# A change to a kernel

A Trainium2 kernel in Tile for eight cores. Each change is traced through the code before it is run; then its result is given, and at the end why.

## The inputs

From the reference program:

~~~python
D_MODEL = 1024
BATCH = 1
SEQ = 1024
DEPTH = 1
DSA_HEADS = D_MODEL // 128
DSA_HEAD_DIM = 64
DSA_LATENT = D_MODEL // 8
IDX_HEADS = 4
IDX_DIM = 32
TOPK_MAX = 256
DIFF_HEADS = D_MODEL // 256
DIFF_QK_DIM = 64
DIFF_V_DIM = 2 * DIFF_QK_DIM
DSA_OUT = DSA_HEADS * DSA_HEAD_DIM
DIFF_OUT = DIFF_HEADS * DIFF_V_DIM
MIX_WIDTH = DSA_OUT + DIFF_OUT
IN_SPLITS = (DSA_HEADS * DSA_HEAD_DIM,
             DSA_LATENT,
             IDX_HEADS * IDX_DIM,
             IDX_DIM,
             IDX_HEADS,
             DIFF_HEADS * 2 * DIFF_QK_DIM,
             DIFF_HEADS * 2 * DIFF_QK_DIM,
             DIFF_HEADS * DIFF_V_DIM)
IN_WIDTH = sum(IN_SPLITS)
Q_BLOCK = 128
N_GROUPS = 4
EXPERTS_PER_GROUP = 8
N_EXPERTS = N_GROUPS * EXPERTS_PER_GROUP
EXPERT_TOPK = 2
D_EXPERT = D_MODEL // 4
EPS = 1e-6
kernel_name = "hybrid_dsa_diffattn_hmoe_block"
_drawn_inputs = setup_float32
def setup_float32(seed: int = 0) -> dict:
    key = jax.random.key(0)
    ks = jax.random.split(key, 26)
    f32 = jnp.float32
    D = D_MODEL
    def nrm(k, shape, std):
        return jax.random.normal(k, shape, f32) * std
    def gain(k, shape):
        return 1.0 + 0.05 * jax.random.normal(k, shape, f32)
    return {
        "x": nrm(ks[0], (BATCH, SEQ, D), 1.0),
        "c": nrm(ks[1], (BATCH, D), 1.0),
        "w_ada": nrm(ks[2], (DEPTH, D, 6 * D), 0.5 * D ** -0.5),
        "b_ada": nrm(ks[3], (DEPTH, 6 * D), 0.02),
        "g_attn": gain(ks[4], (DEPTH, D)),
        "w_in": nrm(ks[5], (DEPTH, D, IN_WIDTH), D ** -0.5),
        "g_kv": gain(ks[6], (DEPTH, DSA_LATENT)),
        "w_uk": nrm(ks[7], (DEPTH, DSA_HEADS, DSA_LATENT, DSA_HEAD_DIM), DSA_LATENT ** -0.5),
        "w_uv": nrm(ks[8], (DEPTH, DSA_HEADS, DSA_LATENT, DSA_HEAD_DIM), DSA_LATENT ** -0.5),
        "lam_q1": nrm(ks[9], (DEPTH, DIFF_QK_DIM), 0.1),
        "lam_k1": nrm(ks[10], (DEPTH, DIFF_QK_DIM), 0.1),
        "lam_q2": nrm(ks[11], (DEPTH, DIFF_QK_DIM), 0.1),
        "lam_k2": nrm(ks[12], (DEPTH, DIFF_QK_DIM), 0.1),
        "g_sub": gain(ks[13], (DEPTH, DIFF_V_DIM)),
        "w_out": nrm(ks[14], (DEPTH, MIX_WIDTH, D), MIX_WIDTH ** -0.5),
        "g_moe": gain(ks[15], (DEPTH, D)),
        "w_group": nrm(ks[16], (DEPTH, D, N_GROUPS), D ** -0.5),
        "b_group": nrm(ks[17], (DEPTH, N_GROUPS), 0.01),
        "w_router": nrm(ks[18], (DEPTH, D, N_EXPERTS), D ** -0.5),
        "b_router": nrm(ks[19], (DEPTH, N_EXPERTS), 0.01),
        "w_gate": nrm(ks[20], (DEPTH, N_EXPERTS, D, D_EXPERT), D ** -0.5),
        "w_up": nrm(ks[21], (DEPTH, N_EXPERTS, D, D_EXPERT), D ** -0.5),
        "w_down": nrm(ks[22], (DEPTH, N_EXPERTS, D_EXPERT, D), D_EXPERT ** -0.5),
        "g_final": gain(ks[23], (D,)),
    }
def setup_float32(seed=0):
    import zlib
    import numpy as np
    out = dict(_drawn_inputs(seed))
    spreads = {}
    factors = {'g_kv': 7.386,
     'lam_q1': 8.0,
     'lam_k1': 8.0,
     'lam_k2': 43.744,
     'g_sub': 5.134,
     'g_moe': 3.457,
     'b_group': 8.0,
     'b_router': 8.0,
     'lam_q2': 8.0}
    for name, (base, spread) in spreads.items():
        noise = np.random.default_rng([zlib.crc32(name.encode()), seed]).standard_normal(out[name].shape)
        drawn = base * np.exp(spread * noise) if base else spread * noise
        out[name] = __import__('jax').numpy.asarray(drawn.astype(out[name].dtype))
    for name, factor in factors.items():
        out[name] = (out[name] * factor).astype(out[name].dtype)
    return out
def setup_inputs():
    return {k: jnp.asarray(v).astype(jnp.bfloat16) for k, v in setup_float32(0).items()}
~~~

## The kernel

This version passes the check below. Parts that the changes do not touch are left out, as marked.

~~~python
import ml_dtypes
import numpy as np
import concourse.bass as bass
import concourse.tile as tile
from concourse import mybir
from concourse.kernels.custom_comms.mesh import (
    tile_mesh_allgather_device,
    tile_mesh_alltoall_device,
)
F32 = mybir.dt.float32
BF = mybir.dt.bfloat16
F16 = mybir.dt.float16
I32 = mybir.dt.int32
ALU = mybir.AluOpType
AF = mybir.ActivationFunctionType
AX = mybir.AxisListType
GROUPS = [list(range(8))]
EPS = 1e-6
NB = 14
NC_ = 9
NEG = -1e30
def input_shard_spec():
    t = ("core_a", "core_b", "hbm")
    return {
        "c": (None, t),
        "w_ada": (None, t, None),
    }
def dbg(tc, name, ap):
    pass
def kernel(tc, ins, outs):
    nc = tc.nc
    V, S, T, G = nc.vector, nc.scalar, nc.tensor, nc.gpsimd
    out = outs[0]
    pid = nc.sync.partition_id()
# ... lines 35 to 38 left out
    c_kt = nc.inline_tensor(np.ascontiguousarray(kt), name="cst_ktok")
# ... lines 40 to 58 left out
    moe_w = tc.tile_pool(name="moew", bufs=1)
    const = tc.tile_pool(name="const", bufs=1)
    psA = tc.tile_pool(name="psA", bufs=2, space=bass.MemoryType.PSUM)
    psB = tc.tile_pool(name="psB", bufs=4, space=bass.MemoryType.PSUM)
    dr = tc.tile_pool(name="dr", bufs=1, space=bass.MemoryType.DRAM)
    with moe_w as mw, const as cp, psA as pa, psB as pb, dr as dp:
        def big():
            return pa.tile([128, 1024], F32, name="big")
        def one(dt=F32, n=512):
            return pb.tile([128, n], dt, name="one")
        with tc.tile_pool(name="att", bufs=1) as ap_, tc.tile_pool(name="wk", bufs=2) as wk:
            kg_cm = tc.tile_pool(name="kg", bufs=1, side="right")
            kg = kg_cm.__enter__()
            prj_cm = tc.tile_pool(name="prj", bufs=1)
            pj = prj_cm.__enter__()
            ct = cp.tile([128, 1], BF, name="ct")
            nc.sync.dma_start(ct[:], ins["c"][:, :].rearrange("o p -> p o"))
            x = cp.tile([128, 1024], BF, name="x")
# ... lines 77 to 79 left out
            cst = cp.tile([128, 660], F32, name="cst")
# ... lines 81 to 83 left out
            vecs = cp.tile([66, 128], BF, name="vecs")
# ... lines 85 to 89 left out
            ktok = ap_.tile([128, 1024], F16, name="ktok")
            wg = mw.tile([128, 4, 8, 512], BF, name="wg")
            wd = mw.tile([128, 4, 2, 1024], BF, name="wd")
# ... lines 93 to 95 left out
            w_in = pj.tile([128, 8, 2340], BF, name="w_in")
            wsrc = ins["w_in"][0].rearrange("(k p) c -> p k c", p=128)
            nc.sync.dma_start(w_in[:, :, 512:804], wsrc[:, :, 512:804])
            qtok = cp.tile([128, 1], F32, name="qtok")
            nc.sync.dma_start(qtok[:], c_qtok[bass.ds(pid, 1), :].rearrange("o p -> p o"))
            alk = ap_.tile([128, 4096], BF, name="alk")
            G.memset(alk[:], 0.0)
            nc.scalar.dma_start(alk[0:40, :], c_al[:, :])
            ones32 = cp.tile([128, 128], F32, name="ones32")
            V.memset(ones32[:], 1.0)
            onesb = cp.tile([128, 128], BF, name="onesb")
            V.memset(onesb[:], 1.0)
            ones16 = cp.tile([128, 128], F16, name="ones16")
            V.memset(ones16[:], 1.0)
            zero16 = cp.tile([128, 128], F16, name="zero16")
            V.memset(zero16[:], 0.0)
            identb = cp.tile([128, 128], BF, name="identb")
            V.tensor_copy(identb[:], ident)
            ident16 = cp.tile([128, 128], F16, name="ident16")
            V.tensor_copy(ident16[:], ident)
            trib = cp.tile([128, 128], BF, name="trib")
            V.tensor_copy(trib[:], cst[:, 128:256])
            ident4 = ap_.tile([128, 4, 128], BF, name="ident4")
            V.tensor_copy(ident4[:], identb[:].unsqueeze(1).to_broadcast([128, 4, 128]))
            def rstd_of(src, name):
                junk = (pj if name == "a" else a2).tile([128, 1024], BF if name == "a" else F32, name="junk")
                ss = wk.tile([128, 1], F32, name="ss_" + name)
                S.activation(junk[:], src, AF.Square, accum_out=ss[:])
                r = wk.tile([128, 1], F32, name="rs_" + name)
                V.tensor_scalar(r[:], ss[:], 1.0 / 1024, EPS, ALU.mult, ALU.add)
                S.sqrt(r[:], r[:]); V.reciprocal(r[:], r[:])
                return r
            r1 = rstd_of(x[:], "a")
            xn = pj.tile([128, 1024], F32, name="xn")
            V.tensor_scalar(xn[:], x[:], r1[:], None, ALU.mult)
            pt = big()
            for j in range(8):
                T.transpose(pt[:, 128 * j : 128 * (j + 1)], xn[:, 128 * j : 128 * (j + 1)], ident)
            ctf = wk.tile([128, 4], F32, name="ctf")
            S.activation(ctf[:, 0:1], ct[:], AF.Exp, scale=-1.0)
            V.tensor_scalar(ctf[:, 1:2], ctf[:, 0:1], 1.0, None, ALU.add)
            V.reciprocal(ctf[:, 2:3], ctf[:, 1:2])
            V.tensor_tensor(ctf[:, 3:4], ctf[:, 2:3], ct[:], ALU.mult)
            c2 = wk.tile([128, 2], BF, name="c2")
            V.tensor_copy(c2[:, 0:1], ctf[:, 3:4])
            V.tensor_tensor(c2[:, 1:2], ctf[:, 3:4], c2[:, 0:1], ALU.subtract)
            pm = one()
            for j in range(48):
                T.matmul(pm[:, 2 * j : 2 * j + 2], wa[:, 128 * j : 128 * (j + 1)], c2[:], start=True, stop=True)
            modp = wk.tile([128, 48], F32, name="modp")
            V.tensor_reduce(modp[:], pm[:, 0:96].rearrange("p (j t) -> p j t", t=2), AX.X, ALU.add)
            modg = ap_.tile([128, 8, 48], F32, name="modg")
            tile_mesh_allgather_device(tc, modg[:], modp[:], "R p f -> S p R f", replica_groups=GROUPS)
            pv = pb.tile([128, 66], BF, name="one")
            T.transpose(pv[:], vecs[:], identb[0:66, 0:66])
            vT = cp.tile([128, 66], F32, name="vT")
            V.tensor_copy(vT[:], pv[:])
            mod0 = wk.tile([128, 48], F32, name="mod0")
            V.tensor_reduce(mod0[:], modg[:].rearrange("p r j -> p j r"), AX.X, ALU.add)
            mod = cp.tile([128, 48], F32, name="mod")
            V.tensor_tensor(mod[:], mod0[:], vT[:, 0:48], ALU.add)
            A1 = cp.tile([128, 8], F32, name="A1")
            V.scalar_tensor_tensor(A1[:], mod[:, 8:16], 1.0, vT[:, 48:56], ALU.add, ALU.mult)
            A2 = cp.tile([128, 8], F32, name="A2")
            V.scalar_tensor_tensor(A2[:], mod[:, 32:40], 1.0, vT[:, 56:64], ALU.add, ALU.mult)
            gs08 = cp.tile([128, 1], F32, name="gs08")
            V.tensor_scalar(gs08[:], vT[:, 65:66], 0.8, None, ALU.mult)
            def rows(col0, name):
                t = cp.tile([128, 1024], F32, name=name)
                pr = big()
                for j in range(8):
                    dg = wk.tile([128, 128], F32, name="dg")
                    G.tensor_scalar(dg[:], ident, mod[:, col0 + j : col0 + j + 1], None, ALU.mult)
                    T.matmul(pr[:, 128 * j : 128 * (j + 1)], ones32[:], dg[:], start=True, stop=True)
                S.copy(t[:], pr[:])
                return t
            for i, (a, b) in enumerate(((1316, 1828), (1828, 2340), (0, 512), (804, 1316))):
                V.tensor_copy(w_in[:, 0, a : a + 1], mod[:, i : i + 1])
                nc.sync.dma_start(w_in[:, :, a:b], wsrc[:, :, a:b])
            hT = pj.tile([128, 8, 128], F32, name="hT")
            h16 = pj.tile([128, 2, 8, 128], F16, name="h16")
            for j in range(8):
                pj_ = pt[:, 128 * j : 128 * (j + 1)]
                S.activation(
                    h16[:, 0, j, :], pj_, AF.Identity, bias=mod[:, j : j + 1], scale=A1[:, j : j + 1]
                )
                V.tensor_scalar(hT[:, j, :], pj_, A1[:, j : j + 1], mod[:, j : j + 1], ALU.mult, ALU.add)
                if j % 4 == 3:
                    V.tensor_tensor(
                        h16[:, 1, j - 3 : j + 1], hT[:, j - 3 : j + 1], h16[:, 0, j - 3 : j + 1], ALU.subtract
                    )
            dbg(tc, "hT", hT[:])
            def projT(dst, cols):
                n = 0
                for k in range(8):
                    for t in range(2):
                        T.matmul(dst, cols(k), h16[:, t, k, :], start=(n == 0), stop=(n == 15))
                        n += 1
            def split(hi, lo, src):
                S.copy(hi, src)
                V.tensor_tensor(lo, src, hi, ALU.subtract)
            wik4 = pj.tile([128, 8, 4, 32], BF, name="wik4")
            V.tensor_copy(wik4[:], w_in[:, :, 768:800].unsqueeze(2).to_broadcast([128, 8, 4, 32]))
            wiq4 = pj.tile([128, 4, 8, 4, 32], BF, name="wiq4")
            for h in range(4):
                V.tensor_copy(
                    wiq4[:, h], w_in[:, :, 640 + 32 * h : 672 + 32 * h].unsqueeze(2).to_broadcast([128, 8, 4, 32])
                )
            sb1 = kg.tile([128, 384], F16, name="sb1")
            p = one()
            projT(p[:, 0:128], lambda k: wik4[:, k].rearrange("p a b -> p (a b)"))
            S.copy(sb1[:, 0:128], p[:, 0:128])
            for g in (32, 96):
                V.tensor_tensor(sb1[g : g + 32, 0:128], p[g : g + 32, 0:128], sb1[g : g + 32, 0:128], ALU.subtract)
            p = one()
            projT(p[:, 0:128], lambda k: w_in[:, k, 512:640])
            sq = wk.tile([128, 128], F32, name="sq")
            S.square(sq[:], p[:, 0:128])
            p2 = one()
            T.matmul(p2[:, 0:128], ones32[:], sq[:], start=True, stop=True)
            rl = wk.tile([128, 128], F32, name="rl")
            V.tensor_scalar(rl[:], p2[:, 0:128], 1.0 / 128, EPS, ALU.mult, ALU.add)
            S.sqrt(rl[:], rl[:])
            V.reciprocal(rl[:], rl[:])
            dl = wk.tile([128, 128], F32, name="dl")
            V.scalar_tensor_tensor(dl[:], p[:, 0:128], vT[:, 64:65], rl[:], ALU.mult, ALU.mult)
            split(sb1[:, 128:256], sb1[:, 256:384], dl[:])
            K1 = kg.tile([128, 8, 384], F16, name="K1")
            tile_mesh_allgather_device(tc, K1[:], sb1[:], "R p f -> S p R f", replica_groups=GROUPS)
            sb2 = kg.tile([128, 8, 128], F16, name="sb2")
            for f in range(8):
                p = one()
                projT(p[:, 0:128], lambda k: w_in[:, k, 1316 + 128 * f : 1444 + 128 * f])
                S.copy(sb2[:, f, :], p[:, 0:128])
            K2 = kg.tile([128, 8, 1024], F16, name="K2")
            tile_mesh_allgather_device(
                tc, K2[:], sb2[:].rearrange("p a b -> p (a b)"), "R p f -> S p R f", replica_groups=GROUPS
            )
            V.tensor_copy(wg[:, 0, 0, 0:1], sb1[:, 0:1])
            w_uk = ap_.tile([128, 8, 64], BF, name="w_uk")
            nc.sync.dma_start(w_uk[:], ins["w_uk"][0].rearrange("h c d -> c h d"))
            w_uv = ap_.tile([128, 8, 64], BF, name="w_uv")
            nc.sync.dma_start(w_uv[:], ins["w_uv"][0].rearrange("h c d -> c h d"))
            lamv = ap_.tile([128, 4, 64], BF, name="lamv")
            for i, n in enumerate(("lam_q1", "lam_k1", "lam_q2", "lam_k2")):
                nc.sync.dma_start(lamv[:, i, :], ins[n][0].partition_broadcast(128))
            gfin = cp.tile([128, 1024], BF, name="gfin")
            nc.sync.dma_start(gfin[:], ins["g_final"][:].partition_broadcast(128))
            rb = cp.tile([128, 36], BF, name="rb")
            nc.sync.dma_start(rb[:, 0:4], ins["b_group"][0].partition_broadcast(128))
            nc.sync.dma_start(rb[:, 4:36], ins["b_router"][0].partition_broadcast(128))
            wrb = cp.tile([128, 8, 36], BF, name="wrb")
            nc.sync.dma_start(wrb[:, :, 0:4], ins["w_group"][0].rearrange("(k p) c -> p k c", p=128))
            nc.sync.dma_start(wrb[:, :, 4:36], ins["w_router"][0].rearrange("(k p) c -> p k c", p=128))
            nc.sync.dma_start(ktok[:], c_kt[:, :])
            for e in range(4):
                for dst, n in ((wg[:, e, :, 0:256], "w_gate"), (wg[:, e, :, 256:512], "w_up"), (wd[:, e], "w_down")):
                    src = ins[n][0].rearrange("(g s) (k p) c -> p g s k c", s=8, p=128)
                    nc.sync.dma_start(dst, src[:, e, bass.ds(pid, 1), :, :].rearrange("p o k c -> p (o k) c"))
            iqS = ap_.tile([128, 4, 128], F16, name="iqS")
            for h in range(4):
                p = one()
                projT(p[:, 0:128], lambda k: wiq4[:, h, k].rearrange("p a b -> p (a b)"))
                S.copy(iqS[:, h], p[:, 0:128])
                V.tensor_tensor(iqS[64:128, h], p[64:128, 0:128], iqS[64:128, h], ALU.subtract)
            iw = ap_.tile([128, 4], F32, name="iw")
            p = one()
            n = 0
            for k in range(8):
                for t in range(2):
                    T.matmul(p[:, 0:4], h16[:, t, k, :], w_in[:, k, 800:804], start=(n == 0), stop=(n == 15))
                    n += 1
            V.tensor_scalar(iw[:], p[:, 0:4], 0.5 * 32.0**-0.5, None, ALU.mult)
            dq16 = ap_.tile([128, 2, 4, 128], F16, name="dq16")
            fq16 = ap_.tile([128, 4, 128], F16, name="fq16")
            for f in range(4):
                p = one()
                projT(p[:, 0:128], lambda k: w_in[:, k, 128 * f : 128 * (f + 1)])
                split(dq16[:, 0, f], dq16[:, 1, f], p[:, 0:128])
            for f in range(4):
                p = one()
                projT(p[:, 0:128], lambda k: w_in[:, k, 804 + 128 * f : 932 + 128 * f])
                S.copy(fq16[:, f], p[:, 0:128])
            ukT = ap_.tile([128, 4, 128], BF, name="ukT")
            pu = pb.tile([128, 512], BF, name="one")
            for f in range(4):
                T.transpose(
                    pu[:, 128 * f : 128 * (f + 1)], w_uk[:, 2 * f : 2 * f + 2, :].rearrange("p a b -> p (a b)"), identb[:]
                )
            V.tensor_copy(ukT[:].rearrange("p a b -> p (a b)"), pu[:])
            qa = ap_.tile([128, 2, 8, 128], F16, name="qa")
            pq = big()
            for h in range(8):
                b0 = 64 * (h % 2)
                for t in range(2):
                    T.matmul(
                        pq[:, 512 * (h % 2) + 128 * (h // 2) : 512 * (h % 2) + 128 * (h // 2) + 128],
                        ukT[b0 : b0 + 64, h // 2, :],
                        dq16[b0 : b0 + 64, t, h // 2, :],
                        start=(t == 0),
                        stop=(t == 1),
# ... lines 297 to 299 left out
            at2_cm = tc.tile_pool(name="at2", bufs=1)
            a2 = at2_cm.__enter__()
            wr = cp.tile([128, 8, 36], F32, name="wr")
            G.tensor_copy(wr[:], wrb[:])
            zt_ = a2.tile([128, 2048], BF, name="oln")
            G.memset(zt_[:, 0:1024], 0.0)
            ga = rows(16, "ga")
            gm = rows(40, "gm")
            lamt = wk.tile([128, 2, 64], F32, name="lamt")
            V.tensor_tensor(lamt[:], lamv[:, 0:4:2, :], lamv[:, 1:4:2, :], ALU.mult)
            lams = wk.tile([128, 2], F32, name="lams")
            V.tensor_reduce(lams[:], lamt[:], AX.X, ALU.add)
            lame = wk.tile([128, 2], F32, name="lame")
            S.activation(lame[:], lams[:], AF.Exp)
            nlam = cp.tile([128, 1], F32, name="nlam")
            V.tensor_tensor(nlam[:], lame[:, 1:2], lame[:, 0:1], ALU.subtract)
            V.tensor_scalar(nlam[:], nlam[:], -(0.8 - 0.6), None, ALU.add)
            yb = dp.tile([1024, 1024], BF, name="yb")
            for r in range(8):
                nc.sync.dma_start(yb[128 * r : 128 * r + 128, :], zt_[:, 0:1024])
            cbb = a2.tile([128, 1024], BF, name="cbb")
            V.tensor_scalar(cbb[:], ktok[:], qtok[:], NEG, ALU.is_gt, ALU.mult)
            c16 = a2.tile([128, 1024], F16, name="c16")
            V.tensor_scalar(c16[:], ktok[:], qtok[:], -30000.0, ALU.is_gt, ALU.mult)
            kz = a2.tile([128, 1024], F16, name="kz")
            G.tensor_scalar(kz[:], ktok[:], -1.0 / 2048, None, ALU.mult)
            IN = a2.tile([128, 1024], F16, name="IN")
            V.tensor_copy(IN[:].rearrange("c (p r) -> c p r", r=8), K1[:, :, 0:128].rearrange("c r p -> c p r"))
            sc = a2.tile([128, 1024], F32, name="sc")
            for h in range(4):
                p = big()
                for f in range(2):
                    T.matmul(
                        p[:, 512 * f : 512 * (f + 1)], iqS[:, h, :], IN[:, 512 * f : 512 * (f + 1)], start=True, stop=True
                    )
                rel = a2.tile([128, 1024], F32, name="junk")
                S.activation(rel[:], p[:], AF.Relu)
                if h == 0:
                    V.tensor_scalar(sc[:], rel[:], iw[:, 0:1], None, ALU.mult)
                else:
                    V.scalar_tensor_tensor(sc[:], rel[:], iw[:, h : h + 1], sc[:], ALU.mult, ALU.add)
            dbg(tc, "sc", sc[:])
            D = wk.tile([128, 1], F32, name="D")
            V.tensor_reduce(D[:], sc[:], AX.X, ALU.max, apply_absolute_value=True)
            V.tensor_scalar(D[:], D[:], 1e-20, None, ALU.max)
            rD = wk.tile([128, 1], F32, name="rD")
            V.reciprocal(rD[:], D[:])
            sg = a2.tile([128, 1024], F16, name="IN")
            S.sign(sg[:], sc[:])
            sgc = a2.tile([128, 1024], F16, name="sgc")
            G.tensor_tensor(sgc[:], sg[:], c16[:], ALU.add)
            zt = a2.tile([128, 1024], F32, name="zt")
            V.scalar_tensor_tensor(zt[:], sc[:], 0.0, kz[:], ALU.is_equal, ALU.mult)
            V.tensor_tensor(zt[:], zt[:], sgc[:], ALU.add)
            V.scalar_tensor_tensor(sc[:], sc[:], rD[:], zt[:], ALU.mult, ALU.add)
            s16 = a2.tile([128, 1024], F16, name="c16")
            S.copy(s16[:], sc[:])
            th = wk.tile([128, 1], F32, name="th")
            V.memset(th[:], 0.0)
            cnt = wk.tile([128, 1], F32, name="cnt")
            gg = wk.tile([128, 1], F32, name="gg")
            cj = a2.tile([128, 1024], F16, name="cj")
# ... lines 362 to 367 left out
            hi = wk.tile([128, 1], F32, name="hi")
            lo = wk.tile([128, 1], F32, name="lo")
# ... lines 370 to 372 left out
            wn = a2.tile([128, 1024], F32, name="zt")
            V.tensor_scalar(wn[:], sc[:], hi[:], -1e31, ALU.is_ge, ALU.mult)
            V.tensor_tensor(wn[:], wn[:], sc[:], ALU.add)
            t8 = wk.tile([128, 8], F32, name="t8")
            V.max(t8[:], wn[:])
            jj = wk.tile([128, 1], F32, name="jj")
            V.tensor_scalar(jj[:], cnt[:], -1.0, 255.0, ALU.mult, ALU.add)
            oh = wk.tile([128, 8], F32, name="oh")
            V.tensor_scalar(oh[:], cst[:, 521:529], jj[:], None, ALU.is_equal)
            V.tensor_tensor(oh[:], oh[:], t8[:], ALU.mult)
            thr = wk.tile([128, 1], F32, name="thr")
# ... lines 384 to 387 left out
            mneg = a2.tile([128, 1024], BF, name="sgc")
            V.tensor_scalar(mneg[:], sc[:], thr[:], NEG, ALU.is_lt, ALU.mult)
            dbg(tc, "mneg", mneg[:])
            oT = ap_.tile([128, 2, 8, 128], F16, name="oT")
            Vn = a2.tile([128, 2, 8, 128], F16, name="Vn")
            Fv = a2.tile([128, 8, 4, 128], F16, name="Fv")
            def chunk(t, lo_, kc):
                return t[:, :, lo_ + 16 * kc : lo_ + 16 * kc + 16].rearrange("c r p -> c p r")
            KN = a2.tile([128, 2, 1024], F16, name="KN")
            FN = a2.tile([128, 4, 1024], F16, name="FN")
# ... lines 398 to 407 left out
            for t in range(2):
                pz = pb.tile([128, 8, 128], F16, name="one")
# ... lines 410 to 412 left out
            for h in range(4):
                fvn = wk.tile([128, 1024], F16, name="fvn")
# ... lines 415 to 418 left out
                pz = pb.tile([128, 8, 128], F16, name="one")
# ... lines 420 to 423 left out
            wo_cm = tc.tile_pool(name="wo", bufs=1, side="right")
            wo = wo_cm.__enter__()
            w_out = wo.tile([128, 8, 1024], BF, name="w_out")
            nc.sync.dma_start(w_out[:], ins["w_out"][0].rearrange("(k p) c -> p k c", p=128))
            def attention(kind):
                dsa = kind == 0
                mask = mneg if dsa else cbb
                M = wk.tile([128, 8], F32, name="M")
# ... lines 432 to 449 left out
                Mn = wk.tile([128, 40], BF, name="Mn")
                G.memset(Mn[:, 0:32], 0.0)
                V.tensor_scalar(Mn[:, 32:40], M[:], -1.0, None, ALU.mult)
                pz = pb.tile([40, 128], BF, name="one")
                T.transpose(pz[:], Mn[:], identb[:])
                R0 = 1024 + 1024 * kind
                R = alk[:, R0 : R0 + 1024].rearrange("p (h q) -> p h q", h=8)
# ... lines 457 to 462 left out
                oln = a2.tile([128, 8, 128], F32, name="oln")
                o2 = [one(), one()]
                d2 = [one(), one()]
                for kc in range(8):
# ... lines 467 to 498 left out
                    pT = wk.tile([128, 8 * n], F16, name="pT")
# ... lines 500 to 524 left out
                    if kc % 2:
                        for g in range(2):
                            qs = slice(q0 - 16, q0 + 16)
                            rd = wo.tile([128, 4, 32], F32, name="rd%d" % g)
# ... lines 529 to 535 left out
                if dsa:
                    ol = a2.tile([128, 2, 1024], F16, name="hT")
# ... lines 538 to 553 left out
                else:
                    ov = oln[:].rearrange("e (m h) q -> e m h q", h=4, m=2)
                    av = wo.tile([128, 4, 128], F32, name="av")
                    V.scalar_tensor_tensor(av[:], ov[:, 1], nlam[:], ov[:, 0], ALU.mult, ALU.add)
                    sqd = wo.tile([128, 512], F32, name="sqd")
# ... lines 559 to 561 left out
                    rs = wo.tile([128, 512], F32, name="rs")
# ... lines 563 to 565 left out
                    on = wo.tile([128, 512], F32, name="on")
# ... lines 567 to 573 left out
            attention(0)
            dbg(tc, "oT", oT[:].rearrange("p a b c -> p (a b c)"))
            po = big()
            n = 0
            for k in range(8):
                for t in range(2):
                    for f in range(2):
                        T.matmul(
                            po[:, 512 * f : 512 * f + 512],
                            oT[:, t, k, :],
                            w_out[:, k, 512 * f : 512 * f + 512],
                            start=(k == 0 and t == 0),
                            stop=(k == 7 and t == 1),
                        )
            x2 = cp.tile([128, 1024], F32, name="x2")
            V.tensor_tensor(x2[:], po[:], ga[:], ALU.mult)
            V.tensor_tensor(x2[:], x2[:], x[:], ALU.add)
            dbg(tc, "x2", x2[:])
            r2 = rstd_of(x2[:], "b")
            xn2 = a2.tile([128, 1024], F32, name="xn")
            V.tensor_scalar(xn2[:], x2[:], r2[:], None, ALU.mult)
            pt = big()
            for j in range(8):
                T.transpose(pt[:, 128 * j : 128 * (j + 1)], xn2[:, 128 * j : 128 * (j + 1)], ident)
            h2T = a2.tile([128, 8, 128], F32, name="hT")
            for j in range(8):
                V.tensor_scalar(
                    h2T[:, j, :],
                    pt[:, 128 * j : 128 * (j + 1)],
                    A2[:, j : j + 1],
                    mod[:, 24 + j : 25 + j],
                    ALU.mult,
                    ALU.add,
                )
            h2Tb = a2.tile([128, 8, 128], BF, name="h2Tb")
            S.copy(h2Tb[:], h2T[:])
            pl = one()
            for k in range(8):
                T.matmul(pl[:, 0:36], h2T[:, k, :], wr[:, k, :], start=(k == 0), stop=(k == 7))
            ph = pb.tile([128, 1024], BF, name="one")
            for k in range(8):
                T.transpose(ph[:, 128 * k : 128 * k + 128], h2Tb[:, k, :], identb[:])
            h2b = cp.tile([128, 1024], BF, name="h2b")
            V.tensor_copy(h2b[:], ph[:])
            h2d = dp.tile([1024, 1024], BF, name="h2d")
            tile_mesh_allgather_device(tc, h2d[:], h2b[:], "R p d -> S (R p) d", replica_groups=GROUPS)
            lg = wk.tile([128, 36], F32, name="lg")
            V.tensor_tensor(lg[:], pl[:, 0:36], rb[:], ALU.add)
            dbg(tc, "lg", lg[:])
            gmx = wk.tile([128, 4], F32, name="gmx")
            V.tensor_reduce(gmx[:, 0:1], lg[:, 0:4], AX.X, ALU.max)
            V.tensor_scalar(gmx[:, 1:2], gmx[:, 0:1], -1.0, None, ALU.mult)
            ge4 = wk.tile([128, 4], F32, name="ge4")
# ... lines 627 to 629 left out
            gn = wk.tile([128, 4], F32, name="gn")
            V.tensor_scalar(gn[:], lg[:, 0:4], gmx[:, 0:1], NEG, ALU.is_lt, ALU.mult)
            em = wk.tile([128, 4, 8], F32, name="em")
# ... lines 633 to 639 left out
            e8 = wk.tile([128, 8], F32, name="e8")
            V.max(e8[:], emf)
            dv = wk.tile([128, 4], F32, name="dv")
# ... lines 643 to 646 left out
            w12 = cp.tile([128, 2], F32, name="w12")
            V.tensor_tensor(w12[:, 0:1], dv[:, 3:4], gmx[:, 3:4], ALU.mult)
            V.tensor_tensor(w12[:, 1:2], w12[:, 0:1], dv[:, 1:2], ALU.mult)
            i8 = wk.tile([128, 8], mybir.dt.uint32, name="i8")
            V.max_index(i8[:], e8[:], emf)
            i8f = wk.tile([128, 2], F32, name="i8f")
            V.tensor_copy(i8f[:], i8[:, 0:2])
            gt = wk.tile([128, 32], F32, name="gt")
            V.tensor_scalar(gt[:], iot[:, 0:32], i8f[:, 0:1], None, ALU.is_equal)
            V.scalar_tensor_tensor(gt[:], iot[:, 0:32], i8f[:, 1:2], gt[:], ALU.is_equal, ALU.add)
            gts = wk.tile([128, 8, 4], F32, name="gts")
            V.tensor_copy(gts[:], gt[:].rearrange("p (g s) -> p s g", s=8))
            dbg(tc, "gt", gt[:])
            ge = cp.tile([128, 8, 4], F32, name="ge")
            s7 = wk.tile([128, 2], mybir.dt.uint32, name="s7")
            V.tensor_scalar(s7[:], i8[:, 0:2], 7, None, ALU.bitwise_and)
            yix = cp.tile([128, 2], I32, name="yix")
# ... lines 664 to 667 left out
        with tc.tile_pool(name="moe", bufs=1) as mo, tc.tile_pool(name="mk", bufs=2) as mk:
            gef = ge[:].rearrange("p r e -> p (r e)")
            mb = mo.tile([128, 32], BF, name="mb")
# ... lines 671 to 674 left out
            tokid = mo.tile([128, 8], F16, name="tokid")
            V.tensor_copy(tokid[:], cst[:, 513:521])
            tot = mo.tile([128, 9, 4], F32, name="tot")
# ... lines 678 to 680 left out
            rank = mo.tile([128, 32], F32, name="rank")
            V.tensor_tensor(rank[:], pp[:, 0:32], tot[:, 0:8, :].rearrange("p r e -> p (r e)"), ALU.add)
            def slots(name, off):
                s4 = mo.tile([128, 8, 4], F32, name=name + "4")
                V.tensor_tensor(
                    s4[:],
                    rank[:].rearrange("p (r e) -> p r e", e=4),
                    off.unsqueeze(1).to_broadcast([128, 8, 4]),
                    ALU.add,
                )
                V.tensor_tensor(s4[:], s4[:], ge[:], ALU.mult)
                s1 = mo.tile([128, 8], F32, name=name)
                V.tensor_reduce(s1[:], s4[:], AX.X, ALU.add)
                return s1
            lt = mo.tile([128, 32], F32, name="lt")
            V.scalar_tensor_tensor(lt[:], rank[:], 127.5, gef, ALU.is_lt, ALU.mult)
            first = mo.tile([128, 8], F32, name="first")
            V.tensor_reduce(first[:], lt[:].rearrange("p (r e) -> p r e", e=4), AX.X, ALU.add)
            any_ = mo.tile([128, 8], F32, name="any_")
            V.tensor_reduce(any_[:], ge[:], AX.X, ALU.add)
            sl1 = slots("sl1", cst[:, 545:549])
            nf = mo.tile([128, 8], F32, name="nf")
            V.tensor_scalar(nf[:], first[:], -30000.0, 30000.0, ALU.mult, ALU.add)
            V.tensor_tensor(sl1[:], sl1[:], nf[:], ALU.add)
            io16 = mo.tile([128, 512], F16, name="io16")
            V.tensor_copy(io16[:, 0:256], iot)
            V.tensor_scalar(io16[:, 256:512], iot, 256.0, None, ALU.add)
            def perm(slot, w):
                PM = mk.tile([128, 8, w], F16, name="PM")
# ... lines 710 to 722 left out
                tk = mk.tile([128, nb], F32, name="tk")
                V.tensor_scalar(tk[:], pi[:, 0:nb], -1.0, 0.0, ALU.add, ALU.max)
                ti = mk.tile([128, nb], I32, name="ti")
# ... lines 726 to 728 left out
                to = mk.tile([128, nb], I32, name="to")
                V.tensor_scalar(to[:], tk[:], -1.0, None, ALU.add)
                return ti, to
            def gather(ti, nb):
                xs = []
                for e in range(nb):
                    xe = mk.tile([128, 1024], BF, name="xe%d" % e)
                    G.indirect_dma_start(
                        out=xe[:],
                        out_offset=None,
                        in_=h2d[:],
                        in_offset=bass.IndirectOffsetOnAxis(ap=ti[:, e : e + 1], axis=0),
                    )
                    xs.append(xe)
                return xs
            def ffn(xs, to, c0, gw, dw):
                nb = len(xs)
                n = 128 * nb
                xT = mk.tile([128, 8, n], BF, name="xT")
                for b in range(nb):
                    px = pb.tile([128, 8, 128], BF, name="one")
# ... lines 750 to 753 left out
                hid = mk.tile([128, 2, n], BF, name="hid")
                for f in range(2):
# ... lines 756 to 759 left out
                    sg_ = mk.tile([128, n], F32, name="sg_")
                    S.activation(sg_[:], pg[:, 0:n], AF.Silu)
                    V.tensor_tensor(hid[:, f], sg_[:], pu_[:, 0:n], ALU.mult)
                for b in range(nb):
# ... lines 764 to 773 left out
                    ye = mk.tile([128, 1024], BF, name="ye")
# ... lines 775 to 786 left out
            tl = mo.tile([128, 4, 4], F32, name="tl")
# ... lines 788 to 793 left out
            cum = mo.tile([128, 5], F32, name="cum")
            V.memset(cum[:, 0:1], 0.0)
            nt = mo.tile([128, 4], F32, name="nt")
# ... lines 797 to 799 left out
            nit = mo.tile([128, 1], I32, name="nit")
            V.tensor_copy(nit[:], cum[:, 4:5])
            cb = mo.tile([128, 4], F32, name="cb")
# ... lines 803 to 816 left out
            with tc.For_i(0, n_it) as _i:
                ee = mk.tile([128, 2], F32, name="ee")
                le = mk.tile([128, 4], F32, name="le")
                V.tensor_scalar(le[:], cum[:, 1:5], 0.5, None, ALU.is_lt)
                V.tensor_reduce(ee[:, 0:1], le[:], AX.X, ALU.add)
                ei = mk.tile([128, 1], I32, name="ei")
# ... lines 823 to 835 left out
            yr = dp.tile([1024, 1024], BF, name="yr")
# ... lines 837 to 839 left out
            yy = mo.tile([128, 2, 1024], BF, name="yy")
# ... lines 841 to 847 left out
            ys = mo.tile([128, 1024], F32, name="ys")
            V.tensor_scalar(ys[:], yy[:, 0, :], w12[:, 0:1], None, ALU.mult)
            V.scalar_tensor_tensor(ys[:], yy[:, 1, :], w12[:, 1:2], ys[:], ALU.mult, ALU.add)
            x3 = mo.tile([128, 1024], F32, name="x3")
            V.tensor_tensor(x3[:], ys[:], gm[:], ALU.mult)
            V.tensor_tensor(x3[:], x3[:], x2[:], ALU.add)
            junk = mo.tile([128, 1024], F32, name="junk3")
            ss = mo.tile([128, 2], F32, name="ss3")
# ... lines 856 to 858 left out
            ob = mo.tile([128, 1024], BF, name="ob")
            V.scalar_tensor_tensor(ob[:], x3[:], ss[:, 1:2], gfin[:], ALU.mult, ALU.mult)
            oe = mo.tile([128, 8, 1024], BF, name="oe")
# ... lines 862 to 864 left out
~~~

## The check

Each version is built for the chip and then run in the instruction-level simulator with its race detector on. The run must end, and the outputs must be finite and agree with the reference within bounds. A version can fail by a data race, a semaphore race, a deadlock, NaN or inf, wrong values, a read of memory that it has not written, or a refusal by the build. The simulator fills memory that was never written with NaN and refuses most reads of bytes that still belong to an earlier tile. Tile gives a tile its slot at its first write; tiles of one tag take their slots in the order in which the code first writes them, while other ready work may be reordered; a deadlock over slots is found when the kernel is built.

## Change 1, to the kernel above

~~~diff
--- before.py
+++ after.py
@@ -118,7 +118,7 @@
             ident4 = ap_.tile([128, 4, 128], BF, name="ident4")
             V.tensor_copy(ident4[:], identb[:].unsqueeze(1).to_broadcast([128, 4, 128]))
             def rstd_of(src, name):
-                junk = (pj if name == "a" else a2).tile([128, 1024], BF if name == "a" else F32, name="junk")
+                junk = (ap_ if name == "a" else a2).tile([128, 1024], F16 if name == "a" else F32, name="IN" if name == "a" else "junk")
                 ss = wk.tile([128, 1], F32, name="ss_" + name)
                 S.activation(junk[:], src, AF.Square, accum_out=ss[:])
                 r = wk.tile([128, 1], F32, name="rs_" + name)
@@ -126,11 +126,11 @@
                 S.sqrt(r[:], r[:]); V.reciprocal(r[:], r[:])
                 return r
             r1 = rstd_of(x[:], "a")
-            xn = pj.tile([128, 1024], F32, name="xn")
-            V.tensor_scalar(xn[:], x[:], r1[:], None, ALU.mult)
+            xn = pj.tile([128, 8, 128], F32, name="xn")
+            V.tensor_scalar(xn[:].rearrange("p a b -> p (a b)"), x[:], r1[:], None, ALU.mult)
             pt = big()
             for j in range(8):
-                T.transpose(pt[:, 128 * j : 128 * (j + 1)], xn[:, 128 * j : 128 * (j + 1)], ident)
+                T.transpose(pt[:, 128 * j : 128 * (j + 1)], xn[:, j, :], ident)
             ctf = wk.tile([128, 4], F32, name="ctf")
             S.activation(ctf[:, 0:1], ct[:], AF.Exp, scale=-1.0)
             V.tensor_scalar(ctf[:, 1:2], ctf[:, 0:1], 1.0, None, ALU.add)
@@ -160,30 +160,26 @@
             V.scalar_tensor_tensor(A2[:], mod[:, 32:40], 1.0, vT[:, 56:64], ALU.add, ALU.mult)
             gs08 = cp.tile([128, 1], F32, name="gs08")
             V.tensor_scalar(gs08[:], vT[:, 65:66], 0.8, None, ALU.mult)
-            def rows(col0, name):
-                t = cp.tile([128, 1024], F32, name=name)
-                pr = big()
-                for j in range(8):
-                    dg = wk.tile([128, 128], F32, name="dg")
-                    G.tensor_scalar(dg[:], ident, mod[:, col0 + j : col0 + j + 1], None, ALU.mult)
-                    T.matmul(pr[:, 128 * j : 128 * (j + 1)], ones32[:], dg[:], start=True, stop=True)
-                S.copy(t[:], pr[:])
-                return t
-            for i, (a, b) in enumerate(((1316, 1828), (1828, 2340), (0, 512), (804, 1316))):
-                V.tensor_copy(w_in[:, 0, a : a + 1], mod[:, i : i + 1])
-                nc.sync.dma_start(w_in[:, :, a:b], wsrc[:, :, a:b])
+            gd = dp.tile([24, 128], F32, name="gd")
+            ga = cp.tile([128, 1024], F32, name="ga")
+            gm = cp.tile([128, 1024], F32, name="gm")
             hT = pj.tile([128, 8, 128], F32, name="hT")
             h16 = pj.tile([128, 2, 8, 128], F16, name="h16")
-            for j in range(8):
-                pj_ = pt[:, 128 * j : 128 * (j + 1)]
-                S.activation(
-                    h16[:, 0, j, :], pj_, AF.Identity, bias=mod[:, j : j + 1], scale=A1[:, j : j + 1]
-                )
-                V.tensor_scalar(hT[:, j, :], pj_, A1[:, j : j + 1], mod[:, j : j + 1], ALU.mult, ALU.add)
-                if j % 4 == 3:
-                    V.tensor_tensor(
-                        h16[:, 1, j - 3 : j + 1], hT[:, j - 3 : j + 1], h16[:, 0, j - 3 : j + 1], ALU.subtract
-                    )
+            def modulate(dst, src, A, b0):
+                for j in (0, 4, 1, 5, 2, 6, 3, 7):
+                    pj_ = src[:, 128 * j : 128 * (j + 1)]
+                    if j < 4:
+                        V.tensor_scalar(
+                            dst[:, j, :], pj_, A[:, j : j + 1], mod[:, b0 + j : b0 + j + 1], ALU.mult, ALU.add
+                        )
+                    else:
+                        S.activation(
+                            dst[:, j, :], pj_, AF.Identity, bias=mod[:, b0 + j : b0 + j + 1], scale=A[:, j : j + 1]
+                        )
+            modulate(hT, pt, A1, 0)
+            for j in (4, 0):
+                S.copy(h16[:, 0, j : j + 4], hT[:, j : j + 4])
+                V.tensor_tensor(h16[:, 1, j : j + 4], hT[:, j : j + 4], h16[:, 0, j : j + 4], ALU.subtract)
             dbg(tc, "hT", hT[:])
             def projT(dst, cols):
                 n = 0
@@ -201,6 +197,26 @@
                 V.tensor_copy(
                     wiq4[:, h], w_in[:, :, 640 + 32 * h : 672 + 32 * h].unsqueeze(2).to_broadcast([128, 8, 4, 32])
                 )
+            nc.sync.dma_start(ktok[:], c_kt[:, :])
+            w_uk = ap_.tile([128, 8, 64], BF, name="w_uk")
+            nc.sync.dma_start(w_uk[:], ins["w_uk"][0].rearrange("h c d -> c h d"))
+            w_uv = ap_.tile([128, 8, 64], BF, name="w_uv")
+            nc.sync.dma_start(w_uv[:], ins["w_uv"][0].rearrange("h c d -> c h d"))
+            lamv = ap_.tile([128, 4, 64], BF, name="lamv")
+            for i, n in enumerate(("lam_q1", "lam_k1", "lam_q2", "lam_k2")):
+                nc.sync.dma_start(lamv[:, i, :], ins[n][0].partition_broadcast(128))
+            gfin = cp.tile([128, 1024], BF, name="gfin")
+            nc.sync.dma_start(gfin[:], ins["g_final"][:].partition_broadcast(128))
+            rb = cp.tile([128, 36], BF, name="rb")
+            nc.sync.dma_start(rb[:, 0:4], ins["b_group"][0].partition_broadcast(128))
+            nc.sync.dma_start(rb[:, 4:36], ins["b_router"][0].partition_broadcast(128))
+            wrb = cp.tile([128, 8, 36], BF, name="wrb")
+            nc.sync.dma_start(wrb[:, :, 0:4], ins["w_group"][0].rearrange("(k p) c -> p k c", p=128))
+            nc.sync.dma_start(wrb[:, :, 4:36], ins["w_router"][0].rearrange("(k p) c -> p k c", p=128))
+            nc.sync.dma_start(gd[0:8, :].rearrange("j p -> p j"), mod[:, 16:24])
+            nc.sync.dma_start(gd[8:16, :].rearrange("j p -> p j"), mod[:, 40:48])
+            nc.sync.dma_start(ga[:], gd[0:8, :].rearrange("j p -> (j p)").partition_broadcast(128))
+            nc.sync.dma_start(gm[:], gd[8:16, :].rearrange("j p -> (j p)").partition_broadcast(128))
             sb1 = kg.tile([128, 384], F16, name="sb1")
             p = one()
             projT(p[:, 0:128], lambda k: wik4[:, k].rearrange("p a b -> p (a b)"))
@@ -222,36 +238,6 @@
             split(sb1[:, 128:256], sb1[:, 256:384], dl[:])
             K1 = kg.tile([128, 8, 384], F16, name="K1")
             tile_mesh_allgather_device(tc, K1[:], sb1[:], "R p f -> S p R f", replica_groups=GROUPS)
-            sb2 = kg.tile([128, 8, 128], F16, name="sb2")
-            for f in range(8):
-                p = one()
-                projT(p[:, 0:128], lambda k: w_in[:, k, 1316 + 128 * f : 1444 + 128 * f])
-                S.copy(sb2[:, f, :], p[:, 0:128])
-            K2 = kg.tile([128, 8, 1024], F16, name="K2")
-            tile_mesh_allgather_device(
-                tc, K2[:], sb2[:].rearrange("p a b -> p (a b)"), "R p f -> S p R f", replica_groups=GROUPS
-            )
-            V.tensor_copy(wg[:, 0, 0, 0:1], sb1[:, 0:1])
-            w_uk = ap_.tile([128, 8, 64], BF, name="w_uk")
-            nc.sync.dma_start(w_uk[:], ins["w_uk"][0].rearrange("h c d -> c h d"))
-            w_uv = ap_.tile([128, 8, 64], BF, name="w_uv")
-            nc.sync.dma_start(w_uv[:], ins["w_uv"][0].rearrange("h c d -> c h d"))
-            lamv = ap_.tile([128, 4, 64], BF, name="lamv")
-            for i, n in enumerate(("lam_q1", "lam_k1", "lam_q2", "lam_k2")):
-                nc.sync.dma_start(lamv[:, i, :], ins[n][0].partition_broadcast(128))
-            gfin = cp.tile([128, 1024], BF, name="gfin")
-            nc.sync.dma_start(gfin[:], ins["g_final"][:].partition_broadcast(128))
-            rb = cp.tile([128, 36], BF, name="rb")
-            nc.sync.dma_start(rb[:, 0:4], ins["b_group"][0].partition_broadcast(128))
-            nc.sync.dma_start(rb[:, 4:36], ins["b_router"][0].partition_broadcast(128))
-            wrb = cp.tile([128, 8, 36], BF, name="wrb")
-            nc.sync.dma_start(wrb[:, :, 0:4], ins["w_group"][0].rearrange("(k p) c -> p k c", p=128))
-            nc.sync.dma_start(wrb[:, :, 4:36], ins["w_router"][0].rearrange("(k p) c -> p k c", p=128))
-            nc.sync.dma_start(ktok[:], c_kt[:, :])
-            for e in range(4):
-                for dst, n in ((wg[:, e, :, 0:256], "w_gate"), (wg[:, e, :, 256:512], "w_up"), (wd[:, e], "w_down")):
-                    src = ins[n][0].rearrange("(g s) (k p) c -> p g s k c", s=8, p=128)
-                    nc.sync.dma_start(dst, src[:, e, bass.ds(pid, 1), :, :].rearrange("p o k c -> p (o k) c"))
             iqS = ap_.tile([128, 4, 128], F16, name="iqS")
             for h in range(4):
                 p = one()
@@ -266,6 +252,15 @@
                     T.matmul(p[:, 0:4], h16[:, t, k, :], w_in[:, k, 800:804], start=(n == 0), stop=(n == 15))
                     n += 1
             V.tensor_scalar(iw[:], p[:, 0:4], 0.5 * 32.0**-0.5, None, ALU.mult)
+            sb2 = kg.tile([128, 8, 128], F16, name="sb2")
+            for f in range(8):
+                p = one()
+                projT(p[:, 0:128], lambda k: w_in[:, k, 1316 + 128 * f : 1444 + 128 * f])
+                S.copy(sb2[:, f, :], p[:, 0:128])
+            K2 = kg.tile([128, 8, 1024], F16, name="K2")
+            tile_mesh_allgather_device(
+                tc, K2[:], sb2[:].rearrange("p a b -> p (a b)"), "R p f -> S p R f", replica_groups=GROUPS
+            )
             dq16 = ap_.tile([128, 2, 4, 128], F16, name="dq16")
             fq16 = ap_.tile([128, 4, 128], F16, name="fq16")
             for f in range(4):
@@ -276,6 +271,22 @@
                 p = one()
                 projT(p[:, 0:128], lambda k: w_in[:, k, 804 + 128 * f : 932 + 128 * f])
                 S.copy(fq16[:, f], p[:, 0:128])
+            IN = ap_.tile([128, 1024], F16, name="IN")
+            V.tensor_copy(IN[:].rearrange("c (p r) -> c p r", r=8), K1[:, :, 0:128].rearrange("c r p -> c p r"))
+            sc = ap_.tile([128, 1024], F32, name="sc")
+            for h in range(4):
+                p = big()
+                for f in range(2):
+                    T.matmul(
+                        p[:, 512 * f : 512 * (f + 1)], iqS[:, h, :], IN[:, 512 * f : 512 * (f + 1)], start=True, stop=True
+                    )
+                rel = pj.tile([128, 8, 128], F32, name=("xn", "hT")[h % 2])
+                S.activation(rel[:].rearrange("p a b -> p (a b)"), p[:], AF.Relu)
+                if h == 0:
+                    V.tensor_scalar(sc[:], rel[:].rearrange("p a b -> p (a b)"), iw[:, 0:1], None, ALU.mult)
+                else:
+                    V.scalar_tensor_tensor(sc[:], rel[:].rearrange("p a b -> p (a b)"), iw[:, h : h + 1], sc[:], ALU.mult, ALU.add)
+            dbg(tc, "sc", sc[:])
             ukT = ap_.tile([128, 4, 128], BF, name="ukT")
             pu = pb.tile([128, 512], BF, name="one")
             for f in range(4):
@@ -303,8 +314,6 @@
             G.tensor_copy(wr[:], wrb[:])
             zt_ = a2.tile([128, 2048], BF, name="oln")
             G.memset(zt_[:, 0:1024], 0.0)
-            ga = rows(16, "ga")
-            gm = rows(40, "gm")
             lamt = wk.tile([128, 2, 64], F32, name="lamt")
             V.tensor_tensor(lamt[:], lamv[:, 0:4:2, :], lamv[:, 1:4:2, :], ALU.mult)
             lams = wk.tile([128, 2], F32, name="lams")
@@ -317,34 +326,23 @@
             yb = dp.tile([1024, 1024], BF, name="yb")
             for r in range(8):
                 nc.sync.dma_start(yb[128 * r : 128 * r + 128, :], zt_[:, 0:1024])
+            G.tensor_copy(wg[:, 0, 0, 0:1], K2[:, 0, 0:1])
+            for e in range(4):
+                for dst, n in ((wg[:, e, :, 0:256], "w_gate"), (wg[:, e, :, 256:512], "w_up"), (wd[:, e], "w_down")):
+                    src = ins[n][0].rearrange("(g s) (k p) c -> p g s k c", s=8, p=128)
+                    nc.sync.dma_start(dst, src[:, e, bass.ds(pid, 1), :, :].rearrange("p o k c -> p (o k) c"))
             cbb = a2.tile([128, 1024], BF, name="cbb")
             V.tensor_scalar(cbb[:], ktok[:], qtok[:], NEG, ALU.is_gt, ALU.mult)
             c16 = a2.tile([128, 1024], F16, name="c16")
             V.tensor_scalar(c16[:], ktok[:], qtok[:], -30000.0, ALU.is_gt, ALU.mult)
             kz = a2.tile([128, 1024], F16, name="kz")
             G.tensor_scalar(kz[:], ktok[:], -1.0 / 2048, None, ALU.mult)
-            IN = a2.tile([128, 1024], F16, name="IN")
-            V.tensor_copy(IN[:].rearrange("c (p r) -> c p r", r=8), K1[:, :, 0:128].rearrange("c r p -> c p r"))
-            sc = a2.tile([128, 1024], F32, name="sc")
-            for h in range(4):
-                p = big()
-                for f in range(2):
-                    T.matmul(
-                        p[:, 512 * f : 512 * (f + 1)], iqS[:, h, :], IN[:, 512 * f : 512 * (f + 1)], start=True, stop=True
-                    )
-                rel = a2.tile([128, 1024], F32, name="junk")
-                S.activation(rel[:], p[:], AF.Relu)
-                if h == 0:
-                    V.tensor_scalar(sc[:], rel[:], iw[:, 0:1], None, ALU.mult)
-                else:
-                    V.scalar_tensor_tensor(sc[:], rel[:], iw[:, h : h + 1], sc[:], ALU.mult, ALU.add)
-            dbg(tc, "sc", sc[:])
             D = wk.tile([128, 1], F32, name="D")
             V.tensor_reduce(D[:], sc[:], AX.X, ALU.max, apply_absolute_value=True)
             V.tensor_scalar(D[:], D[:], 1e-20, None, ALU.max)
             rD = wk.tile([128, 1], F32, name="rD")
             V.reciprocal(rD[:], D[:])
-            sg = a2.tile([128, 1024], F16, name="IN")
+            sg = ap_.tile([128, 1024], F16, name="IN")
             S.sign(sg[:], sc[:])
             sgc = a2.tile([128, 1024], F16, name="sgc")
             G.tensor_tensor(sgc[:], sg[:], c16[:], ALU.add)
@@ -574,20 +572,21 @@
             attention(0)
             dbg(tc, "oT", oT[:].rearrange("p a b c -> p (a b c)"))
             po = big()
-            n = 0
-            for k in range(8):
-                for t in range(2):
-                    for f in range(2):
+            x2 = cp.tile([128, 1024], F32, name="x2")
+            for f in range(2):
+                for k in (4, 5, 6, 7, 0, 1, 2, 3):
+                    for t in range(2):
                         T.matmul(
                             po[:, 512 * f : 512 * f + 512],
                             oT[:, t, k, :],
                             w_out[:, k, 512 * f : 512 * f + 512],
-                            start=(k == 0 and t == 0),
-                            stop=(k == 7 and t == 1),
+                            start=(k == 4 and t == 0),
+                            stop=(k == 3 and t == 1),
                         )
-            x2 = cp.tile([128, 1024], F32, name="x2")
-            V.tensor_tensor(x2[:], po[:], ga[:], ALU.mult)
-            V.tensor_tensor(x2[:], x2[:], x[:], ALU.add)
+            for f in range(2):
+                fs = slice(512 * f, 512 * f + 512)
+                V.tensor_tensor(x2[:, fs], po[:, fs], ga[:, fs], ALU.mult)
+                V.tensor_tensor(x2[:, fs], x2[:, fs], x[:, fs], ALU.add)
             dbg(tc, "x2", x2[:])
             r2 = rstd_of(x2[:], "b")
             xn2 = a2.tile([128, 1024], F32, name="xn")
@@ -596,15 +595,7 @@
             for j in range(8):
                 T.transpose(pt[:, 128 * j : 128 * (j + 1)], xn2[:, 128 * j : 128 * (j + 1)], ident)
             h2T = a2.tile([128, 8, 128], F32, name="hT")
-            for j in range(8):
-                V.tensor_scalar(
-                    h2T[:, j, :],
-                    pt[:, 128 * j : 128 * (j + 1)],
-                    A2[:, j : j + 1],
-                    mod[:, 24 + j : 25 + j],
-                    ALU.mult,
-                    ALU.add,
-                )
+            modulate(h2T, pt, A2, 24)
             h2Tb = a2.tile([128, 8, 128], BF, name="h2Tb")
             S.copy(h2Tb[:], h2T[:])
             pl = one()
~~~

### Trace

1. The hunks in order.
 - `rstd_of`: for "a", `junk` moves from `pj` BF to `ap_` F16 under tag "IN".
 - `xn` becomes [128, 8, 128]; the transposes read `xn[:, j, :]`.
 - `rows` goes, and so does the loop over `((1316, 1828), (1828, 2340), (0, 512), (804, 1316))`. `gd` (DRAM), `ga`, `gm` and `modulate` come in; `hT` and `h16` are formed by halves.
 - Small loads move up (`ktok`, `w_uk`, `w_uv`, `lamv`, `gfin`, `rb`, `wrb`), and four DMAs through `gd` are added.
 - The `sb2`/`K2` block moves below `iw`; the `wg`/`wd` loads move below `yb`.
 - The `IN`/`sc` index scores move above `ukT`; `rel` takes tags "xn" and "hT" in `pj`.
 - The two `rows` calls go; `wg` gets a one-element write from `K2`.
 - `sg` takes "IN" in `ap_`.
 - The output projection runs f outermost, k from 4; `x2` is made in halves; `h2T` uses `modulate`.

2. `junk` under "IN" in `ap_`, bufs=1. The tag's first writers in code order are `S.activation(junk[:], src, AF.Square, ...)`, then `V.tensor_copy(IN[:]...)`, then `S.sign(sg[:], sc[:])`. All three are [128, 1024] F16. `junk` is never read, and `IN` is last read by the h=3 score matmuls, which come before `sg` in the code through `sc`. No later tile is needed by an earlier one, so no slot cycle forms. The second call picks `a2` with "junk", and `a2` is entered by then.

3. `xn`: the write goes through `rearrange("p a b -> p (a b)")`, contiguous 1024 elements. `xn[:, j, :]` is the same 128 columns as before.

4. The removed loop. Which lines did it carry? `V.tensor_copy(w_in[:, 0, a : a + 1], mod[:, i : i + 1])` wrote a single column each, evidently to hold the load back until `mod`. `nc.sync.dma_start(w_in[:, :, a:b], wsrc[:, :, a:b])` loaded the data: columns 1316–1827, 1828–2339, 0–511 and 804–1315. The other load is `nc.sync.dma_start(w_in[:, :, 512:804], wsrc[:, :, 512:804])`, just after `w_in` is made. Together they covered 0–2339.

 Is the loop put back elsewhere? The added lines contain DMAs into `ktok`, `w_uk`, `w_uv`, `lamv`, `gfin`, `rb`, `wrb`, `gd`, `ga`, `gm`, `wg` and `wd`. None names `w_in` as a destination. Could a left-out line load it? `w_in = pj.tile([128, 8, 2340], BF, name="w_in")` stands after left-out lines 93 to 95, and from there to line 297 of the old text every line is printed. Lines 297 to 299 come after all projections. So after the change only columns 512–803 are written.

5. Readers of `w_in`, by column.
 - `wik4` reads 768–799: written.
 - `wiq4`, h=0: 640–671; h=3: 736–767: written.
 - The latent reads 512–639, `iw` reads 800–803: written.
 - `sb2`, f=0: `w_in[:, k, 1316 + 128 * f : 1444 + 128 * f]` is 1316–1443; f=4: 1828–1955; f=7: 2212–2339. Never written.
 - `dq16`, f=0: 0–127; f=3: 384–511. Never written.
 - `fq16`, f=0: 804–931; f=3: 1188–1315. Never written.

 The slot exists, since the 512–803 DMA is the first write of the tile. No dependency can therefore hold these matmuls for a load that does not exist; they wait only for `h16` and PSUM. The stationary operand of the first such matmul on each path is memory that nothing in the kernel wrote. Printed lines show no earlier tile in `pj` whose bytes would lie there, so the bytes are the simulator's NaN fill.

6. How would it appear? The first access on the path is the PE reading unwritten SBUF. The read precedes any output. If it were allowed to run, NaN would go through `sb2` into `K2`, and through `dq16` into `qa`. The check lists a read of unwritten memory as a failure of its own, and that is the earliest event.

7. `modulate`. `big` is 1024 F32, which is 4 KiB, two banks. j<4 are VectorE reads of bank 0, j≥4 ScalarE reads of bank 1. The Trainium skill says two engines on the same bank and quadrant collide while different banks do not; here the banks differ. `mod[:, 0:8]` as bias and `A1` as scale match the old expressions. `h16[:, 0]` is now a rounding of `hT`, and `h16[:, 1]` the remainder, on j 4–7 and then 0–3, all eight covered.

8. `gd`. `gd[0:8, :].rearrange("j p -> p j")` receives `mod[:, 16:24]`, so `gd[j, p] = mod[p, 16+j]`. `ga[:, 128j+p]` then reads that value on every partition, equal to the old ones-times-diagonal product. Rows 16–23 are neither written nor read. The Trainium skill warns that two DMAs on one queue are not ordered without a wait; `gd` is a pool tile, so the write-to-read dependency is tracked and a semaphore wait generated. The destinations are distinct elements.

9. `rel` alternates "xn" (h=0, 2) and "hT" (h=1, 3), each one slot of 4 KiB. The old `xn` ends with the transposes, the old `hT` with the `h16` subtractions. h=2 waits for the h=0 `tensor_scalar`. These releases all lie earlier in the code. `sc` in `ap_` lives past `pj`, as its later readers need.

10. `wg`: `G.tensor_copy(wg[:, 0, 0, 0:1], K2[:, 0, 0:1])` reads SBUF F16 and writes SBUF BF, legal for GpSimd; the `w_gate` DMA for e=0 overwrites that column afterwards.

11. The output projection: in each half of `po` (one bank) the group opens at k=4, t=0 and closes at k=3, t=1, 16 matmuls; the two halves use separate banks and run one after the other. `x2` halves cover 0–1023.

12. Weighing. The missing loads of `w_in` columns 0–511 and 804–2339 are certain on every schedule, and no printed or hidden line can supply them. Nothing else examined fails. The forecast is a refused read of unwritten SBUF at a projection matmul for `sb2`, `dq16` or `fq16`; if the read itself were not flagged, NaN would follow.

Verdict before the run: it reads memory that it has not written, or goes out of bounds (chance of passing: 3 in 100).

### Result

The version read memory that it had not written, or went out of bounds.

~~~text
concourse.bass_interp.WorkerFailure: Worker process crashed during simulation: 1 (exit code 1), 2 (exit code 1), 3 (exit code 1), 4 (exit code 1), 5 (exit code 1), 6 (exit code 1), 7 (exit code 1), 8 (exit code 1)
Worker 1 raised RuntimeError: Attempt to read data for sbuf tensor w_in_140 (id: 13) accessed memory that's uninitialized
(The other workers' errors are in this exception's `raised`, and on stderr.)
~~~

## Trying a fix

Steps 4 and 5 of the trace found this fault. The message names `w_in_140`, the tile `w_in`, as uninitialized; its printed part is Worker 1's and gives no columns. A repair has to restore the four loads ahead of the first projection that reads them.

~~~diff
--- before.py
+++ after.py
@@ -161,4 +161,7 @@
             gs08 = cp.tile([128, 1], F32, name="gs08")
             V.tensor_scalar(gs08[:], vT[:, 65:66], 0.8, None, ALU.mult)
+            for i, (a, b) in enumerate(((1316, 1828), (1828, 2340), (0, 512), (804, 1316))):
+                V.tensor_copy(w_in[:, 0, a : a + 1], mod[:, i : i + 1])
+                nc.sync.dma_start(w_in[:, :, a:b], wsrc[:, :, a:b])
             gd = dp.tile([24, 128], F32, name="gd")
             ga = cp.tile([128, 1024], F32, name="ga")
~~~

The four ranges and the kept load of 512 to 803 cover all 2340 columns, and each projection now waits for its load. The patch adds no tile, so the space total stays. The residual risk is a fault the first one hid: the path through `gd`, the `rel` tiles in `pj`, the longer life of `sc` in `ap_`, or the rounding of `h16` from `hT`. Each reads as sound in the printed code. Chance of passing: 85 in 100.

The patched version passed the check.

The run confirms that the four loads were missing and that the rest of change 1 passes with them, as a whole; no run tested a hunk alone, and the patched version was not run on a chip. The patch cures the fault. It gives up one deletion of the change: the one-column copies from `mod` again hold each load until `mod` exists, and no run shows whether that order is needed. By the printed code the four loads could also stand without the copies, anywhere between the making of `w_in` and the projections that read them; that form was not run.

## Why change 1 failed

The rule that decides the case, that memory may not be read before the kernel has written it, comes from the check's text. Tile orders a read after the writes that stand before it in the code; it cannot supply a missing one. Before the change the deleted loop protected these columns: its DMAs filled them, and nothing outside the loop writes them. A chip would be harmed too, since by the code those columns of SBUF never receive the weights, whatever bytes lie there (not run).

The trace in hindsight. The forecast was right. Step 4 decided it by asking what the deleted loop carried and searching the added DMAs for a `w_in` destination; step 5 sorted the readers by column, and its ranges recount correctly. Step 4's claim about the printed stretch leans on the markers: the lines left out between 35 and 95 lie before `w_in` is made, and 297 to 299 and all later ones come after the projections, so it holds. Step 5's "the bytes are the simulator's NaN fill" was not needed, since the read itself was refused. That result settles the open point of step 6. The patched version keeps the `modulate`, `gd`, `rel`, `wg` and `po` lines, which supports steps 7 to 11 in the simulator only.

To carry over. When a change deletes or moves code that writes a tile, list every range that this code filled, and for each range that is still read find a remaining writer that stands before the read. A loop that pairs a small ordering write with a DMA is easy to take for ordering alone.
